# A change to a kernel

A Trainium2 kernel in Tile. Each change is traced through the code before it is run; then its result is given, and at the end why.

## The reference

~~~python
import numpy as np
def setup_inputs():
    batch, n_heads, seq_t, seq_s, channels = 8, 12, 512, 512, 64
    return {
        "x": np.random.randn(batch, n_heads, seq_t, channels).astype(np.float32),
        "y": np.random.randn(batch, n_heads, seq_s, channels).astype(np.float32),
    }
def reference(x: np.ndarray, y: np.ndarray) -> np.ndarray:
    return np.einsum('bhtc,bhsc->bhts', x, y).astype(np.float32)
import numpy as _np_drawn
_drawn = setup_inputs
def setup_inputs():
    _np_drawn.random.seed(105514959)
    return _drawn()
~~~

## The kernel

This version passes the check below.

~~~python
from contextlib import ExitStack
import concourse.bass as bass
import concourse.tile as tile
from concourse import bass_utils, mybir
from concourse._compat import with_exitstack
@with_exitstack
def kernel_body(
    ctx: ExitStack,
    tc: tile.TileContext,
    x: bass.AP,
    y: bass.AP,
    out: bass.AP,
):
    nc = tc.nc
    B, H, T, C = x.shape
    _, _, S, _ = y.shape
    P = 128
    G = 16
    Q = P // G
    R = T // Q
    NG = B * H // G
    NH = 2 * NG
    V = G // 4
    K = 8
    E = R // K
    D = 32
    SLOTS = 5
    TURNS = NH // 2
    SPLIT = V * NH - 2 * V + 1
    GROUP = 4
    MANY = 2
    BANKS = MANY * K + 2
    BEHIND = {SPLIT: range(3), SPLIT + 4: range(3, 5)}
    APART = ((32, 4, 0), (33, 4, 8), (52, 11, 16), (53, 11, 38))
    REST = 60
    FIFTH = 16
    fp32 = mybir.dt.float32
    bf16 = mybir.dt.bfloat16
    u32 = mybir.dt.uint32
    COPY = mybir.ActivationFunctionType.Copy
    assert C == 2 * D and S == T and R == 2 * D and Q * V == D
    xv = x.rearrange("b h t c -> (b h t c)").rearrange("(g p n) -> g p n", p=P, n=R * C)
    yv = y.rearrange("b h t c -> (b h t c)").rearrange("(g p n) -> g p n", p=P, n=R * C)
    ov = out.rearrange("b h t s -> (b h t s)").rearrange(
        "(o u h q n) -> o h q u n", u=2, h=V, q=Q * E, n=K * S
    )
    wide = out.rearrange("b h t s -> (b h t s)").rearrange(
        "(o u g q n) -> o g q u n", u=2, g=V // 2, q=Q * E, n=2 * K * S
    )
    LONG = range(2 * V, V * NH - 2)
    LATE = (5, 6, 1, 2, 3, 4, 5, 6, 0, 1, 2, 3, 4, 5, 6, 0, 1, 2, 3, 4)
    sb = ctx.enter_context(tc.tile_pool(name="sb", bufs=1))
    ps = ctx.enter_context(tc.tile_pool(name="ps", bufs=1, space=bass.MemoryType.PSUM))
    slot_row = sb.tile([P, SLOTS * K * S], fp32, name="slots")
    slots = [slot_row[:, i * K * S:(i + 1) * K * S] for i in range(SLOTS)]
    keep = sb.tile([P, (NG - 1) * R * D + (2 * NG - 1) * R // 2 * D], u32, name="keep")
    xks = [
        keep[:, i * R * D:(i + 1) * R * D].bitcast(bf16).rearrange("p (r c) -> p r c", c=C)
        for i in range(NG - 1)
    ]
    y_places = [
        keep[:, (2 * (NG - 1) + i) * R // 2 * D:(2 * (NG - 1) + i + 1) * R // 2 * D]
        for i in range(2 * NG - 1)
    ]
    ybs = [y_places[:NG - 1], y_places[NG - 1:]]
    late_row = keep[:, (2 * NG - 1) * R // 2 * D:(2 * NG - 1) * R // 2 * D + 2 * K * S].bitcast(fp32)
    slots += [late_row[:, i * K * S:(i + 1) * K * S] for i in range(2)]
    under_late = {SLOTS: [("yb", 0, b, ch) for b in range(1, NG - 1) for ch in range(2)],
                  SLOTS + 1: [("yb", 1, b, ch) for b in range(NG - 2) for ch in range(2)]}
    spare = sb.tile([P, 2, 5 * D // 2], fp32, name="spare")
    xbs = [sb.tile([P, K * E * D], u32, name=f"xb{half}") for half in range(2)]
    xTs = [sb.tile([P, K * D * E], u32, name=f"xT{i}") for i in range(2)]
    yTs = [sb.tile([P, D * R // 2], u32, name=f"yT{i}") for i in range(2)]
    pms = [ps.tile([P, 4, S], fp32, name=f"pm{i}") for i in range(2)]
    engines = {"act": nc.scalar, "dve": nc.vector, "pool": nc.gpsimd, "pe": nc.tensor, "sp": nc.sync}
    sems, ticks, known, snaps, writer, readers = {}, {}, {e: {} for e in engines}, {}, {}, {}
    def need(name, points, known_by=None, held=None):
        best = {}
        for p, v in points:
            if known[name].get(p, 0) < v:
                best[p] = max(best.get(p, 0), v)
        for p, v in list(best.items()):
            if any(snaps[q, w].get(p, 0) >= v for q, w in best.items() if q != p):
                del best[p]
        if known_by is not None:
            assert all(p in dict(known_by) and v <= dict(known_by)[p] for p, v in best.items())
        for p, v in best.items():
            if held is not None:
                held.append((p, v))
            elif known_by is None:
                engines[name].wait_ge(sems[p], v)
            known[name][p] = v
            for q, w in snaps[p, v].items():
                known[name][q] = max(known[name].get(q, 0), w)
    lanes = {"act": ("act", "ev0", "ev1"), "dve": ("dve", "tr")}
    def emit(name, make, reads=(), writes=(), dma=None, lane=None, known_by=None, held=None):
        points = [writer[r] for r in (*reads, *writes) if r in writer]
        points += [v for w in writes for v in readers.get(w, ())]
        if name == "pool" and name in ticks:
            points.append((name, ticks[name]))
        need(name, points, known_by, held)
        p, step = (lane or name, V if lane == "tr" else 1) if dma is None else (f"dma{dma}", 16)
        if p not in sems:
            sems[p] = tc.alloc_semaphore(p)
        if held is not None:
            held.append(make)
        elif make is not None:
            make().then_inc(sems[p], step)
        at = (p, ticks.get(p, 0) + step)
        ticks[p] = at[1]
        snaps[at] = {**known[name], p: at[1]}
        if dma is None:
            for q in lanes.get(name, (name,)):
                snaps[at][q] = ticks.get(q, 0)
        for r in reads:
            readers.setdefault(r, []).append(at)
        for w in writes:
            writer[w], readers[w] = at, []
    made_slots, loaded, held = [], {}, {}
    in_front = ["dve", "pool", "dve", "act"]
    def copy(name, dst, src, reads, writes):
        emit(
            name,
            lambda: nc.scalar.activation(dst, src, COPY)
            if name == "act"
            else engines[name].tensor_copy(dst, src),
            reads,
            writes,
        )
    def both(i):
        return [("slot", i, 0), ("slot", i, 1)]
    def place(o):
        if o < V * NH - len(LATE):
            return (2 * NG + o + 1) % SLOTS
        return LATE[o - V * NH]
    def slot():
        n = len(made_slots)
        made_slots.append(place(n - 2 * NG))
        return made_slots[-1]
    def load(n):
        i = loaded[n] = slot()
        emit(
            "sp",
            lambda: nc.sync.dma_start(slots[i], (yv if n % 2 else xv)[n // 2]),
            writes=both(i),
            dma=i,
        )
    def compress(n):
        i = loaded.pop(n)
        g = n // 2
        if n % 2 == 0:
            xk = g % (NG - 1)
            dst = xks[xk].rearrange("p r c -> p (r c)")
            copy("act", dst, slots[i], both(i), [("xk", xk)])
            return
        ys = slots[i].rearrange("p (r c) -> p r c", c=C)
        for half in range(2):
            b = g % (NG - 1 + half)
            yv2 = ybs[half][b].bitcast(bf16).rearrange("p (j c w) -> p j w c", j=R // 2, w=2)
            for ch in range(2):
                copy(
                    in_front[2 * half + ch],
                    yv2[ch * 64:(ch + 1) * 64],
                    ys[half * 64:(half + 1) * 64, :, ch * D:(ch + 1) * D].rearrange(
                        "p (j w) c -> p j w c", w=2
                    ),
                    both(i),
                    [("yb", half, b, ch)],
                )
    def rows_together(i):
        return K if i == SPLIT // V else 2 * K
    def mix(i, name, part):
        g, half = divmod(i, 2)
        ch, u = divmod(part, 2)
        lo = half * 64 + u * D
        xk = g % (NG - 1)
        rows = rows_together(i)
        xv2 = xbs[half].bitcast(bf16).rearrange("p (k e c u) -> p k e c u", k=rows, c=D, u=2)
        copy(
            name,
            xv2[part * D:(part + 1) * D, :, :, :, u],
            xks[xk][lo:lo + D, :, ch * D:(ch + 1) * D].rearrange("p (e k) c -> p k e c", k=rows),
            [("xk", xk)],
            [("xb", half, part)],
        )
    def transposes(i):
        g, half = divmod(i, 2)
        b = g % (NG - 1 + half)
        rows = rows_together(i)
        emit(
            "dve",
            lambda: nc.vector.transpose(
                xTs[half].rearrange("p (k r e) -> p k e r", k=rows, r=D),
                xbs[half].rearrange("p (k e c) -> p k e c", k=rows, c=D),
            ),
            [("xb", half, part) for part in range(4)],
            [("xT", half)],
        )
        emit(
            "dve",
            lambda: nc.vector.transpose(
                yTs[half].rearrange("p (r j) -> p j r", r=D),
                ybs[half][b].rearrange("p (j c) -> p j c", c=D),
            ),
            [("yb", half, b, ch) for ch in range(2)],
            [("yT", half)],
            lane="tr",
        )
    def products(o, k):
        i, half, pm = o // V, o // V % 2, k // 4
        emit("pe", None, [("xT", half), ("yT", half)], [("pm", pm)],
             known_by=[(f"ev{pm}", o + 1), ("tr", (i + 1) * V)])
    def four(j, pm, split):
        half, h = divmod(j, V)
        yT = yTs[half].bitcast(bf16)
        for b in range(4):
            if split:
                xT = xTs[half].bitcast(bf16).rearrange("p (k h m) -> p k h m", k=K, h=V)
                last = nc.tensor.matmul(
                    pms[pm][:, b, :], xT[:, 4 * pm + b, h, :], yT[:, h * S:(h + 1) * S],
                    start=True, stop=True,
                )
                continue
            xT = xTs[half].bitcast(bf16).rearrange("p (k h m) -> p k h m", k=2 * K, h=V)
            for i in range(2):
                at = h // 2 * 2 + i
                last = nc.tensor.matmul(
                    pms[pm][i * 64:(i + 1) * 64, b, :], xT[:, h % 2 * K + 4 * pm + b, at, :],
                    yT[:, at * S:(at + 1) * S],
                    start=True, stop=True,
                )
        return last
    def all_products():
        with nc.tensor.Fori(2 * V, 2 * V * TURNS + 1, 2 * V) as t:
            counts = [nc.tensor.snap(t - i) for i in range(2 * V - 1, 0, -1)] + [t]
            def tile(j, split=False):
                if j % V == 0:
                    nc.tensor.wait_ge(sems["tr"], counts[j + V - 1])
                for pm in range(2):
                    nc.tensor.wait_ge(sems[f"ev{pm}"], counts[j])
                    four(j, pm, split).then_inc(sems["pe"], 1)
            def behind(o):
                for step in held[o]:
                    if callable(step):
                        step().then_inc(sems["pe"], 1)
                    else:
                        nc.tensor.wait_ge(sems[step[0]], step[1])
            with nc.tensor.If(t == 2 * V * TURNS):
                for j in range(V):
                    tile(j, True)
                    if j == SPLIT % V:
                        behind(SPLIT)
            with nc.tensor.If(t < 2 * V * TURNS):
                for j in range(V):
                    tile(j)
            for j in range(V, 2 * V):
                tile(j)
                if j == (SPLIT + V) % (2 * V):
                    with nc.tensor.If(t == 2 * V * TURNS):
                        behind(SPLIT + V)
    kept = keep[:, :BANKS * S].bitcast(fp32)
    runs = kept[:, :MANY * K * S].rearrange("p (j n) -> p j n", j=MANY)
    picked = keep[:, (3 * NG + 1) * R // 2 * D:].bitcast(bf16)[:, :BANKS * 96].rearrange("p (b m) -> p b m", b=BANKS)
    def pick():
        half, h = divmod(SPLIT % (2 * V), V)
        xT = xTs[half].bitcast(bf16).rearrange("p (k h q u) -> p k h q u", k=K, h=V, u=2)[:, :, h, :, 0]
        under = [("yb", 1, NG - 2, ch) for ch in range(2)]
        for at, (p, many, first) in enumerate(APART):
            emit(
                "dve",
                lambda: nc.vector.tensor_copy(
                    picked[:, :MANY * K, p:p + 4 * many - 3:4].rearrange("p (j k) e -> p j k e", j=MANY),
                    xT[:, :, first:first + MANY * many].rearrange("p k (j e) -> p j k e", j=MANY),
                ),
                [("xT", half)],
                [("picked", at)] + (under if at == 0 else []),
            )
        for u, rows in enumerate((slice(REST, None), slice(FIFTH + 1, FIFTH + 4))):
            xT = xTs[half].bitcast(bf16).rearrange("p (k h q u) -> p k h q u", k=K, h=V, u=2)[:, :, h, :, u]
            units = 4 * len(range(*rows.indices(4 * 16)))
            emit(
                "dve",
                lambda: nc.vector.tensor_copy(
                    picked[:, MANY * K:, 32 + u::4][:, :, :units].rearrange("p b (r c) -> p b r c", c=4),
                    xT[:, :, rows].rearrange("p (c b) r -> p b r c", b=2),
                ),
                [("xT", half)],
                [("picked", len(APART) + u)],
            )
    def pieces(o):
        half, h = divmod(SPLIT % (2 * V), V)
        yT = yTs[half].bitcast(bf16)
        held[o] = []
        for g in BEHIND[o]:
            pm = (g - BEHIND[o][0]) % 2
            banks = range(g * GROUP, min(BANKS, (g + 1) * GROUP))
            def make(banks=banks, pm=pm):
                for b, bank in enumerate(banks):
                    last = nc.tensor.matmul(
                        pms[pm][:96, b, :], picked[:, bank, :], yT[:, h * S:(h + 1) * S],
                        start=True, stop=True,
                    )
                return last
            emit(
                "pe", make, [("picked", at) for at in range(len(APART) + 2)] + [("yT", half)],
                [("pm", pm)], held=held[o],
            )
            copy(
                "act" if pm else "dve", kept[:96, banks[0] * S:(banks[-1] + 1) * S],
                pms[pm].rearrange("p j s -> p (j s)")[:96, :len(banks) * S],
                [("pm", pm)], [("xk", g)],
            )
        need("pe", [v for pm in range(2) for v in readers[("pm", pm)]], held=held[o])
    def step(at):
        to = spare[0:17:4, :, at * D // 2:(at + 1) * D // 2]
        emit(
            "pool",
            lambda: nc.gpsimd.dma_start(to, xv[0, 0:5].rearrange("p (a b c) -> p a b c", a=2, c=D)[:, :, 0, :D // 2]),
            dma="side",
        )
    def send():
        dst, dst1 = (ov[SPLIT // V, SPLIT % V][:, u] for u in range(2))
        for p, many, first in APART:
            name = "sp" if many == 4 else "pool"
            if first == APART[-1][2]:
                step(4)
            emit(
                name,
                lambda: engines[name].dma_start(
                    dst[first:first + MANY * many].rearrange("(j e) n -> e j n", j=MANY),
                    runs[p:p + 4 * many - 3:4],
                ),
                reads=[("xk", g) for g in range(NG - 1)],
                dma=made_slots[-1] if name == "sp" else "side",
            )
        for to, src in (
            (dst[REST:], kept[32:93:4, MANY * K * S:]),
            (dst1[FIFTH + 1:FIFTH + 4], kept[33:78:4, MANY * K * S:]),
        ):
            to = to.rearrange("r (c n) -> (r c) n", c=4)
            emit(
                "sp",
                lambda: nc.sync.dma_start(to, src),
                reads=[("xk", g) for g in range(NG - 1)],
                dma=made_slots[-1],
            )
    def store(o, s):
        i, h = divmod(o, V)
        to, src = ov[i, h], slots[s]
        if i != SPLIT // V:
            second = h % 2
            to = wide[i, h // 2][:, :, second * K * S:(second + 1) * K * S]
            one = place(o - second)
            if o in LONG and place(o - second + 1) == one + 1 != SLOTS:
                if second or o < V * NH - 4 * V:
                    need("sp", [writer[at] for at in both(s)])
                if second:
                    row, at = (slot_row, one) if one < SLOTS else (late_row, 0)
                    to, src = wide[i, h // 2], row[:, at * K * S:(at + 2) * K * S]
                    emit("sp", lambda: nc.sync.dma_start(to, src), reads=both(s - 1) + both(s), dma=s)
                return
        if o == SPLIT:
            to = to[:, 1]
            emit("sp", lambda: nc.sync.dma_start(to[::4], src[1::8]), reads=both(s), dma=s)
            for c in range(1, 4):
                emit("sp", lambda: nc.sync.dma_start(to[c:FIFTH:4], src[2 * c + 1:2 * FIFTH:8]), reads=both(s), dma=s)
                emit(
                    "pool",
                    lambda: nc.gpsimd.dma_start(to[FIFTH + 4 + c::4], src[2 * FIFTH + 9 + 2 * c::8]),
                    reads=both(s),
                    dma="side",
                )
                step(c)
            return
        emit("sp", lambda: nc.sync.dma_start(to, src), reads=both(s), dma=s)
    def result(o, s):
        for k in range(0, K, 4):
            pm = k // 4
            products(o, k)
            emit(
                "act",
                lambda: nc.scalar.activation(
                    slots[s][:, k * S:(k + 4) * S], pms[pm].rearrange("p j s -> p (j s)"), COPY
                ),
                [("pm", pm)],
                [("slot", s, pm)] + under_late.pop(s, []) * (pm == 0),
                lane=f"ev{pm}",
            )
        if o < V * NH - 1:
            store(o, s)
    def prepare(i):
        if i < NH:
            transposes(i)
        if i + 1 < NH:
            for part in range(4):
                mix(i + 1, "dve", part)
    with tc.tile_critical(sync_engine=mybir.EngineType.Pool) as work:
        for at in range(2):
            sems[f"ev{at}"] = tc.alloc_semaphore(f"ev{at}")
            ticks[f"ev{at}"] = 1
            nc.scalar.sem_inc(sems[f"ev{at}"], 1)
        for g in range(SLOTS):
            load(g)
        step(0)
        for half, name in enumerate(("dve", "pool")):
            emit(
                name,
                lambda: engines[name].memset(xbs[half], 0.0),
                writes=[("xb", half, part) for part in range(4)],
            )
        front = []
        for n in range(2 * NG):
            if n == 11:
                result(3, slot())
            compress(n)
            mix(n // 4, "pool", n % 4)
            if n == 4:
                transposes(0)
            if n < 5:
                load(n + SLOTS)
            elif n in (6, 8):
                load(n // 2 + 7)
            elif n < 10:
                front.append(slot())
            if n > 7 and n < 11:
                result(n - 8, front[n - 8])
            if n == 9:
                transposes(1)
        prepare(2)
        for o in range(V, V * NH):
            result(o, slot())
            if o in BEHIND:
                pieces(o)
            if o == max(BEHIND):
                send()
            if o % V == V - 1:
                prepare(o // V + 2)
            if o == SPLIT - V - 1:
                pick()
        all_products()
    with tc.tile_critical() as rest:
        need("dve", [(p, ticks[p]) for p in ("dmaside", *(f"dma{i}" for i in range(len(slots))))])
    tc.add_manual_dep(
        rest, work.name,
        mybir.DependencyInfo(mybir.DependencyClass.NoSync, mybir.DependencyReason.DATA),
        reason="the transfers are awaited behind the work",
    )
    last = nc.sync.dma_start(wide[NH - 1, V // 2 - 1][:, :, K * S:], slots[made_slots[-1]])
    tc.add_manual_dep(
        last.ins, rest.name,
        mybir.DependencyInfo(mybir.DependencyClass.NoSync, mybir.DependencyReason.DATA),
        reason="the other transfers are awaited while the last store runs",
    )
_INS = ['x', 'y']
_OUTS = [((8, 12, 512, 512), 'float32')]
def kernel(**inputs):
    import numpy as _np
    import concourse.bacc as _bacc
    import concourse.tile as _tile
    from concourse import mybir as _mybir
    from concourse.bass_utils import run_bass_kernel_spmd as _run
    nc = _bacc.Bacc("TRN2", target_bir_lowering=False, num_devices=1)
    arrays, args = {}, []
    for name in _INS:
        a = _np.ascontiguousarray(inputs[name])
        if a.dtype.kind in "iu":
            a = a.astype(_np.int64)
        arrays[f"in_{name}_dram"] = a
        args.append(nc.dram_tensor(f"in_{name}_dram", a.shape, _mybir.dt.from_np(a.dtype), kind="ExternalInput").ap())
    for i, (shape, dtype) in enumerate(_OUTS):
        dt = _mybir.dt.from_np(_np.dtype(dtype))
        args.append(nc.dram_tensor(f"out_{i}_dram", shape, dt, kind="ExternalOutput").ap())
    with _tile.TileContext(nc) as tc:
        kernel_body(tc, *args)
    r = _run(nc, [arrays], core_ids=[0])
    got = tuple(r.results[0][f"out_{i}_dram"] for i in range(len(_OUTS)))
    return got[0]
~~~

## The check

Each version is built for the chip and then run in the instruction-level simulator with its race detector on. The run must end, and the outputs must be finite and agree with the reference within bounds. A version can fail by a data race, a semaphore race, a deadlock, NaN or inf, wrong values, a read of memory that it has not written, or a refusal by the build. The simulator fills memory that was never written with NaN and refuses most reads of bytes that still belong to an earlier tile. Tile gives a tile its slot at its first write; tiles of one tag take their slots in the order in which the code first writes them, while other ready work may be reordered; a deadlock over slots is found when the kernel is built.

## Change 1, to the kernel above

~~~diff
--- before.py
+++ after.py
@@ -31,9 +31,11 @@
     MANY = 2
     BANKS = MANY * K + 2
     BEHIND = {SPLIT: range(3), SPLIT + 4: range(3, 5)}
-    APART = ((32, 4, 0), (33, 4, 8), (52, 11, 16), (53, 11, 38))
+    APART = [(p + 2 * u, many, first, u) for u in range(2)
+             for p, many, first in ((32, 4, 0), (33, 4, 8), (52, 11, 16), (53, 11, 38))]
     REST = 60
-    FIFTH = 16
+    EARLY = 33
+    UNITS = ((0, 0, 10), (0, 10, 16), (1, 0, 12), (1, 12, 16))
     fp32 = mybir.dt.float32
     bf16 = mybir.dt.bfloat16
     u32 = mybir.dt.uint32
@@ -48,7 +50,7 @@
         "(o u g q n) -> o g q u n", u=2, g=V // 2, q=Q * E, n=2 * K * S
     )
     LONG = range(2 * V, V * NH - 2)
-    LATE = (5, 6, 1, 2, 3, 4, 5, 6, 0, 1, 2, 3, 4, 5, 6, 0, 1, 2, 3, 4)
+    LATE = (5, 6, 1, 2, 3, 4, 5, 6, 0, 1, 2, 3, 4, None, 5, 6, 0, 1, 2, 3)
     sb = ctx.enter_context(tc.tile_pool(name="sb", bufs=1))
     ps = ctx.enter_context(tc.tile_pool(name="ps", bufs=1, space=bass.MemoryType.PSUM))
     slot_row = sb.tile([P, SLOTS * K * S], fp32, name="slots")
@@ -67,7 +69,7 @@
     slots += [late_row[:, i * K * S:(i + 1) * K * S] for i in range(2)]
     under_late = {SLOTS: [("yb", 0, b, ch) for b in range(1, NG - 1) for ch in range(2)],
                   SLOTS + 1: [("yb", 1, b, ch) for b in range(NG - 2) for ch in range(2)]}
-    spare = sb.tile([P, 2, 5 * D // 2], fp32, name="spare")
+    spare = sb.tile([P, 2, 2 * D], fp32, name="spare")
     xbs = [sb.tile([P, K * E * D], u32, name=f"xb{half}") for half in range(2)]
     xTs = [sb.tile([P, K * D * E], u32, name=f"xT{i}") for i in range(2)]
     yTs = [sb.tile([P, D * R // 2], u32, name=f"yT{i}") for i in range(2)]
@@ -134,8 +136,8 @@
             return (2 * NG + o + 1) % SLOTS
         return LATE[o - V * NH]
     def slot():
-        n = len(made_slots)
-        made_slots.append(place(n - 2 * NG))
+        o = len(made_slots) - 2 * NG
+        made_slots.append(place(o + (o >= SPLIT)))
         return made_slots[-1]
     def load(n):
         i = loaded[n] = slot()
@@ -247,9 +249,10 @@
                         nc.tensor.wait_ge(sems[step[0]], step[1])
             with nc.tensor.If(t == 2 * V * TURNS):
                 for j in range(V):
-                    tile(j, True)
                     if j == SPLIT % V:
                         behind(SPLIT)
+                    else:
+                        tile(j, True)
             with nc.tensor.If(t < 2 * V * TURNS):
                 for j in range(V):
                     tile(j)
@@ -263,26 +266,24 @@
     picked = keep[:, (3 * NG + 1) * R // 2 * D:].bitcast(bf16)[:, :BANKS * 96].rearrange("p (b m) -> p b m", b=BANKS)
     def pick():
         half, h = divmod(SPLIT % (2 * V), V)
-        xT = xTs[half].bitcast(bf16).rearrange("p (k h q u) -> p k h q u", k=K, h=V, u=2)[:, :, h, :, 0]
+        xT = xTs[half].bitcast(bf16).rearrange("p (k h q u) -> p k h q u", k=K, h=V, u=2)[:, :, h]
         under = [("yb", 1, NG - 2, ch) for ch in range(2)]
-        for at, (p, many, first) in enumerate(APART):
+        for at, (p, many, first, u) in enumerate(APART):
             emit(
                 "dve",
                 lambda: nc.vector.tensor_copy(
                     picked[:, :MANY * K, p:p + 4 * many - 3:4].rearrange("p (j k) e -> p j k e", j=MANY),
-                    xT[:, :, first:first + MANY * many].rearrange("p k (j e) -> p j k e", j=MANY),
+                    xT[:, :, first:first + MANY * many, u].rearrange("p k (j e) -> p j k e", j=MANY),
                 ),
                 [("xT", half)],
                 [("picked", at)] + (under if at == 0 else []),
             )
-        for u, rows in enumerate((slice(REST, None), slice(FIFTH + 1, FIFTH + 4))):
-            xT = xTs[half].bitcast(bf16).rearrange("p (k h q u) -> p k h q u", k=K, h=V, u=2)[:, :, h, :, u]
-            units = 4 * len(range(*rows.indices(4 * 16)))
+        for u in range(2):
             emit(
                 "dve",
                 lambda: nc.vector.tensor_copy(
-                    picked[:, MANY * K:, 32 + u::4][:, :, :units].rearrange("p b (r c) -> p b r c", c=4),
-                    xT[:, :, rows].rearrange("p (c b) r -> p b r c", b=2),
+                    picked[:, MANY * K:, 32 + u::4].rearrange("p b (r c) -> p b r c", c=4),
+                    xT[:, :, REST:, u].rearrange("p (c b) r -> p b r c", b=2),
                 ),
                 [("xT", half)],
                 [("picked", len(APART) + u)],
@@ -319,28 +320,29 @@
             dma="side",
         )
     def send():
-        dst, dst1 = (ov[SPLIT // V, SPLIT % V][:, u] for u in range(2))
-        for p, many, first in APART:
+        dst = [ov[SPLIT // V, SPLIT % V][:, u] for u in range(2)]
+        skips = 1
+        for p, many, first, u in APART:
             name = "sp" if many == 4 else "pool"
-            if first == APART[-1][2]:
-                step(4)
+            if name == "pool" and p > 52:
+                step(skips)
+                skips += 1
             emit(
                 name,
                 lambda: engines[name].dma_start(
-                    dst[first:first + MANY * many].rearrange("(j e) n -> e j n", j=MANY),
+                    dst[u][first:first + MANY * many].rearrange("(j e) n -> e j n", j=MANY),
                     runs[p:p + 4 * many - 3:4],
                 ),
                 reads=[("xk", g) for g in range(NG - 1)],
                 dma=made_slots[-1] if name == "sp" else "side",
             )
-        for to, src in (
-            (dst[REST:], kept[32:93:4, MANY * K * S:]),
-            (dst1[FIFTH + 1:FIFTH + 4], kept[33:78:4, MANY * K * S:]),
-        ):
-            to = to.rearrange("r (c n) -> (r c) n", c=4)
+        for u, lo, hi in UNITS:
             emit(
                 "sp",
-                lambda: nc.sync.dma_start(to, src),
+                lambda: nc.sync.dma_start(
+                    dst[u][REST:].rearrange("r (c n) -> (r c) n", c=4)[lo:hi],
+                    kept[32 + u + 4 * lo:4 * hi + 29 + u:4, MANY * K * S:],
+                ),
                 reads=[("xk", g) for g in range(NG - 1)],
                 dma=made_slots[-1],
             )
@@ -352,26 +354,13 @@
             to = wide[i, h // 2][:, :, second * K * S:(second + 1) * K * S]
             one = place(o - second)
             if o in LONG and place(o - second + 1) == one + 1 != SLOTS:
-                if second or o < V * NH - 4 * V:
+                if second or o < EARLY:
                     need("sp", [writer[at] for at in both(s)])
                 if second:
                     row, at = (slot_row, one) if one < SLOTS else (late_row, 0)
                     to, src = wide[i, h // 2], row[:, at * K * S:(at + 2) * K * S]
                     emit("sp", lambda: nc.sync.dma_start(to, src), reads=both(s - 1) + both(s), dma=s)
                 return
-        if o == SPLIT:
-            to = to[:, 1]
-            emit("sp", lambda: nc.sync.dma_start(to[::4], src[1::8]), reads=both(s), dma=s)
-            for c in range(1, 4):
-                emit("sp", lambda: nc.sync.dma_start(to[c:FIFTH:4], src[2 * c + 1:2 * FIFTH:8]), reads=both(s), dma=s)
-                emit(
-                    "pool",
-                    lambda: nc.gpsimd.dma_start(to[FIFTH + 4 + c::4], src[2 * FIFTH + 9 + 2 * c::8]),
-                    reads=both(s),
-                    dma="side",
-                )
-                step(c)
-            return
         emit("sp", lambda: nc.sync.dma_start(to, src), reads=both(s), dma=s)
     def result(o, s):
         for k in range(0, K, 4):
@@ -428,7 +417,12 @@
                 transposes(1)
         prepare(2)
         for o in range(V, V * NH):
-            result(o, slot())
+            if o == SPLIT:
+                for pm in range(2):
+                    emit("act", None, lane=f"ev{pm}")
+                    nc.scalar.sem_inc(sems[f"ev{pm}"], 1)
+            else:
+                result(o, slot())
             if o in BEHIND:
                 pieces(o)
             if o == max(BEHIND):
~~~

### Trace

1. Hunks, in order.
- `APART` grows to 8 entries with `u`; `FIFTH` goes; `EARLY = 33` and `UNITS` are new.
- `LATE`: o=41 gets None, o=42..47 get slots 5,6,0,1,2,3.
- `spare` free size 80 to 64 per half.
- `slot()` skips o=SPLIT.
- PE loop: in the last turn `tile(1, True)` is dropped and `behind(SPLIT)` stands alone (`pe`, `ev0`, `ev1`).
- `pick`: 8+2 copies into `picked`, both `u`.
- `send`: 8 APART DMAs, steps 1.., four UNITS DMAs out of `kept`.
- `store`: `EARLY` threshold; the o==SPLIT stores and steps go.
- Main loop: o=SPLIT gets tick-only emits and `sem_inc` on `ev0`/`ev1`.

2. Constants. Q=8, R=64, NG=6, NH=12, V=4, K=8, E=8, TURNS=6, SPLIT=41, BANKS=18, BEHIND={41: 0..2, 45: 3..4}. `LATE` covers o=28..47; its index 13 is o=41.

3. `slot()`. The front makes 12 load slots and 4 result slots. Main call k sees o=k until len−12=41, which occurs at result 42: place(42)=5, then 6,0,1,2,3. None is never handed out. In `store`, i=10 skips the `place` branch, so o=40..43 never compute `one + 1` on None. o=44,45: place 0,1, pair, at=0, reads slots 0 and 1. o=46,47 lie outside `LONG` (8..45). o=47 is slot 3, the tail store. `EARLY` adds a need for o=32 only. `send` uses `dma=made_slots[-1]`, slot 1. Do the unwaited DMAs on `dma1` mix counts? Store 45 and eight more sp DMAs go on `dma1`. Slot 1 is never rewritten and `xk` is not rewritten, so only the final full count is awaited.

4. `spare` and `step`. `p > 52` on pool: p=53, 54, 55, so step(1..3), plus step(0). Columns reach 4·16=64=2D, in bounds and disjoint.

5. `picked` columns (banks 0..15). p=32: 32..44 stride 4; 33: 33..45; 34: 34..46; 35: 35..47; 52: 52..92; 53..93; 54..94; 55..95. Slice end for p=55 is 96, legal. The sets are disjoint. Source rows: 0..7, 8..15, 16..37, 38..59, then REST 60..63; q has 1024/(8·4·2)... xT holds K·D·E=2048 u32=4096 bf16, so q=4096/64=64. All 64 rows are covered per u. Banks 16,17: `32+u::4` gives 16 columns for both u (32..92, 33..93), r=4, c=4; source k=(c b), shape [b=2, r=4, c=4] matches.

6. Unwritten `picked` columns 0..31, 48..51 and the residues 2,3 of banks 16,17 hold old bf16 y data from `keep` (offset 19·1024 u32 is y_place 9, through place 10; 1728 bf16 fit inside place 9 = ybs[1][4]). They are finite and written, and feed output partitions that are not sent. `under` names ("yb",1,4) on the first copy; its reader is a DVE transpose on lane `tr`, which DVE's `known` already holds at at==0 and for the later copies.

7. `send` partitions. `runs[p:p+4·many−3:4]` for p=55 ends 96, last 95, within the `[:96]` written. UNITS: (0,0,10): 32:69:4 gives 32..68, 10 rows; (0,10,16): 72:93:4, 6 rows; (1,0,12): 33:78:4, 12 rows; (1,12,16): 81:94:4, 4 rows. Index r·4+c sits at column 32+u+4·index, matching `(r c) n`, n=1024=2 banks (k=2c+b). dst[u] row (q) holds K·S, k-major, as `runs` j. The removed store sent src[2q+1] to dst1[q], so u=1 selects xT's u=1 column. Output of o=41 is covered once in full.

8. PE counts. Emits on "pe": previously o=41 added 2 from `products`; now none, and the loop drops `tile(1,True)` with its two increments. Consistent: 40 (2), pieces 3, 42.. .

9. `ev` counts. Ticks start at 1; tile o waits ev ≥ o+1 and its evacuation raises to o+2. After evac 40 ev=42. The `sem_inc` raises to 43, and tile 42 waits `counts[2]` = t−5 = 43. Values agree. `emit("act", None, lane=...)` has no reads or writes; ticks go to 43, and the first snapshot claims ev0, ev1 at 43/42, with act at its own count.

10. Does tile 42 still wait for its PSUM to be free? `known_by` for o=42 is (ev, 43),(tr,44). Points: readers of pm are the pieces' copies (dve for pm0 g=2, act for pm1 g=1), made known to PE by the trailing `need("pe", ..., held)`. Those waits run in `behind(41)` before tile 42. The assert holds. PSUM is thus protected by dve/act waits, not by ev.

11. Does the first piece wait for evac 40? g=0 writes pm0; readers are (ev0,42); held wait `ev0 ≥ 42`. g=1 waits `ev1 ≥ 42`, unless pruned; the picked writers (dve, emitted at o=36) do not cover it. These waits are new: before they were at 43 after evac 41.

12. Which increments can meet `ev0 ≥ 42`? ACT stream: evac(40,pm0) then_inc ev0, evac(40,pm1) then_inc ev1, then `nc.scalar.sem_inc(ev0)`, `sem_inc(ev1)` with no wait between, since the None emit has no points. The Trainium skill, "PSUM — Partial Sum Buffer", states that a sequencer-only instruction waits only for earlier ones to be dispatched, not completed, so its increment can fire while the engine instruction is in flight. With ev1=41 after evac 39, `sem_inc(ev1)` can raise it to 42 while evac(40,pm1) is still reading pms[1]. The same holds for ev0 if evac(40,pm0) is still in flight. PE's wait ≥42 can therefore be met by either increment. `need("sp", ...)` in store(40) also waits on ev ≥ 42 for slot 4: `reads=both(s)`, so SP's store can be released by the wrong increment too.

13. Consequence. Evac(40,pm1) reads 2048 fp32, about 2 µs. The `sem_inc` fires early; SP's wait ev1≥42 and PE's are met early. The wait being met by an increment unordered with the true one comes before the resulting memory race (piece g=1 into pms[1], store of slot 4 half 1). The initial `sem_inc` of the passing code precedes every ACT instruction and has no competitor, so it differs. Whether the simulator lets the sequencer run ahead of the engine is not said by the Trainium skill.

14. Deadlock check: ev reaches 43 regardless of order; pieces' act copy waits on pe, which waits on ev 42 and dve picks emitted earlier. No cycle. Under `under_late`, slots 5/6 first use at o=28,29 is unchanged; does `kept` (9216 u32) overlap late_row at 11264? No. Slot 5 at o=42 waits for the store of the pair 34,35, read via both(s−1).

15. Weighing. Indices, counts and coverage close. The fault lies in the two bare `sem_inc` after evac 40: waits at value 42 on `ev0`/`ev1` can be met by two different increments with nothing ordering them. The forecast is a semaphore race, ahead of the data race on pms[1] and slot 4 that follows from it; a pass needs the detector to treat `sem_inc` as ordered behind the activations.

Verdict before the run: it fails with a semaphore race (chance of passing: 30 in 100).

### Result

The version failed with a semaphore race.

~~~text
SemaphoreRace: PE (I-639) waits for semaphore $100 ev0 >= 42, which can be met by Activation (I-544) (incremented it to 42) and also by Activation (I-549) (incremented it to 43): on hardware the wait may pass after either.
~~~

## Trying a fix

Step 12 already found this. I-639 is the held PE wait of the first piece, I-544 the evacuation of o=40 from pm0, and I-549 the bare `sem_inc` to 43. ACT must see 42 on both `ev` semaphores before it raises either.

~~~diff
--- before.py
+++ after.py
@@ -420,4 +420,6 @@
             if o == SPLIT:
                 for pm in range(2):
+                    need("act", [(f"ev{pm}", ticks[f"ev{pm}"])])
+                for pm in range(2):
                     emit("act", None, lane=f"ev{pm}")
                     nc.scalar.sem_inc(sems[f"ev{pm}"], 1)
~~~

Two separate `need` calls make ACT wait for `ev0` and `ev1` at 42, so each `sem_inc` follows the increments that waits at 42 count. Neither wait is pruned, since the `ev0` snapshot holds `ev1` at 41. ACT waits only for its own earlier work, so no cycle arises. Counts and tile 42's wait at 43 stay. The remaining risk is a second fault, hidden so far, in `send` or the slot order. Chance of passing: 85 in 100.

The patched version passed the check.

The run confirms that the two ACT waits at 42 remove the race and that no second fault shows; the patched version was not run on a chip. The patch cures the fault and keeps the whole change. It gives up running ACT past the unfinished evacuations of o=40. "ACT must see 42 on both" is too strong: putting the `sem_inc` block behind `pieces(o)` is another place: there ScalarE's copy of piece g=1 waits on `pe`, which PE raises only after its waits at 42.

## Why change 1 failed

For a wait for at least a count, an increment that it did not count is safe when ordered after the wait or after the increments that it counted. The bare `sem_inc` was ordered after neither. The Trainium skill, "PSUM — Partial Sum Buffer", adds that a sequencer-only instruction does not wait for completion.

Before the change, 43 came from the evacuation of o=41, and the initial `sem_inc` lines precede all ScalarE work.

The trace in hindsight. Step 12 decided it, building on the wait `ev0 ≥ 42` derived in step 11. The result settles the doubt of steps 13 and 15: the detector does not order `sem_inc` behind earlier activations. Step 13 dwelt on `ev1` and SP's store, while the message names PE's wait on `ev0`. The forecast data race on `pms[1]` and slot 4, which the message does not report, would follow from the same kind of increment on `ev1`; the patched version waits on `ev1` too.

To carry over. When a skipped instruction is replaced by a bare `sem_inc` to keep a count, list every wait on that semaphore for a value below the one that the `sem_inc` produces, and check that the `sem_inc` is ordered after the wait, or after the increments that the wait counts.
